# A change to a kernel

A Trainium2 kernel in Tile. Each change is traced through the code before it is run; then its result is given, and at the end why.

## The inputs

From the reference program:

~~~python
D_MODEL = 1024
BATCH = 1
SEQ = 512
DEPTH = 1
GRID_W = 64
HEAD_DIM = 64
N_Q_HEADS = 8
N_KV_HEADS = 2
Q_PER_KV = N_Q_HEADS // N_KV_HEADS
ATTN_WIDTH = N_Q_HEADS * HEAD_DIM
KV_WIDTH = N_KV_HEADS * HEAD_DIM
Q_BLOCK = 128
ROPE_THETA = 10000.0
AXIAL_DIM = HEAD_DIM // 2
SSD_D_INNER = D_MODEL
SSD_HEADDIM = 64
SSD_HEADS = SSD_D_INNER // SSD_HEADDIM
SSD_GROUPS = 2
SSD_HEADS_PER_GROUP = SSD_HEADS // SSD_GROUPS
SSD_STATE = 128
CONV_K = 5
CHUNK = 128
CONV_CH = SSD_D_INNER + 2 * SSD_GROUPS * SSD_STATE
N_BRANCH = 2
D_FF = ((8 * D_MODEL // 3 + 255) // 256) * 256
EPS = 1e-6
IN_SPLITS = (ATTN_WIDTH, KV_WIDTH, KV_WIDTH, SSD_D_INNER, CONV_CH, 2 * SSD_HEADS, N_BRANCH * D_MODEL)
D_IN_PROJ = sum(IN_SPLITS)
kernel_name = "hybrid_gqa_ssd_gated_sandwich_block"
_drawn_inputs = setup_inputs
def setup_inputs(seed: int = 0) -> dict:
    key = jax.random.key(seed)
    ks = jax.random.split(key, 24)
    L = DEPTH
    nrm = lambda k, shape, fan_in: jax.random.normal(k, shape, jnp.float32) * fan_in ** -0.5
    gain = lambda k, shape: 1.0 + 0.05 * jax.random.normal(k, shape, jnp.float32)
    dt0 = jnp.exp(jax.random.uniform(ks[6], (2, L, SSD_HEADS), jnp.float32, math.log(1e-3), math.log(1e-1)))
    dt_bias = dt0 + jnp.log(-jnp.expm1(-dt0))
    a_log = jnp.log(jax.random.uniform(ks[7], (2, L, SSD_HEADS), jnp.float32, 1.0, 16.0))
    return {
        "x": jax.random.normal(ks[0], (BATCH, SEQ, D_MODEL), jnp.float32),
        "w_in": nrm(ks[1], (L, D_MODEL, D_IN_PROJ), D_MODEL),
        "q_norm": gain(ks[2], (L, HEAD_DIM)),
        "k_norm": gain(ks[3], (L, HEAD_DIM)),
        "conv_w": nrm(ks[4], (L, CONV_K, CONV_CH), CONV_K),
        "conv_b": 0.02 * jax.random.normal(ks[5], (L, CONV_CH), jnp.float32),
        "dt_bias_f": dt_bias[0],
        "dt_bias_b": dt_bias[1],
        "a_log_f": a_log[0],
        "a_log_b": a_log[1],
        "d_skip": 1.0 + 0.1 * jax.random.normal(ks[8], (L, SSD_HEADS), jnp.float32),
        "ssd_norm": gain(ks[9], (L, SSD_D_INNER)),
        "w_attn_proj": nrm(ks[10], (L, ATTN_WIDTH, D_MODEL), ATTN_WIDTH),
        "w_ssd_proj": nrm(ks[11], (L, SSD_D_INNER, D_MODEL), SSD_D_INNER),
        "w_out": nrm(ks[12], (L, D_MODEL, D_MODEL), D_MODEL),
        "norm1_pre": gain(ks[13], (L, D_MODEL)),
        "norm1_post": gain(ks[14], (L, D_MODEL)),
        "norm2_pre": gain(ks[15], (L, D_MODEL)),
        "norm2_post": gain(ks[16], (L, D_MODEL)),
        "w_gate_up": nrm(ks[17], (L, D_MODEL, 2 * D_FF), D_MODEL),
        "w_down": nrm(ks[18], (L, D_FF, D_MODEL), D_FF),
    }
def setup_inputs(seed=0):
    import zlib
    import numpy as np
    out = dict(_drawn_inputs(seed))
    spreads = {}
    factors = {'q_norm': 8.0, 'k_norm': 8.0, 'conv_b': 2.845}
    for name, (base, spread) in spreads.items():
        noise = np.random.default_rng([zlib.crc32(name.encode()), seed]).standard_normal(out[name].shape)
        drawn = base * np.exp(spread * noise) if base else spread * noise
        out[name] = __import__('jax').numpy.asarray(drawn.astype(out[name].dtype))
    for name, factor in factors.items():
        out[name] = (out[name] * factor).astype(out[name].dtype)
    return out
~~~

## The kernel

This version passes the check below. Parts that the changes do not touch are left out, as marked.

~~~python
import numpy as np
from contextlib import ExitStack
from itertools import chain
import concourse.bass as bass
import concourse.tile as tile
from concourse import mybir
F32 = mybir.dt.float32
F32R = mybir.dt.float32r
BF16 = mybir.dt.bfloat16
I32 = mybir.dt.int32
U32 = mybir.dt.uint32
AF = mybir.ActivationFunctionType
ALU = mybir.AluOpType
AX = mybir.AxisListType
PSUM = bass.MemoryType.PSUM
DRAM = bass.MemoryType.DRAM
P = 128
D = 1024
S = 512
NT = S // P
KD = D // P
HD = 64
NQ = 8
NKV = 2
DFF = 2816
NF = DFF // P
EPS = 1e-6
NG = 2
XBH = 4
KVH = (0, 1, 3)
RBK = (5, 2)
RK = 5
XAT = (0, 0, 2, 4, 6, 8, 8, 8, 8)
WARM = 9
AHEAD = 2
C_TRIF, C_TRIB, C_ID, C_DEL, C_END = 0, 128, 256, 384, 392
R_DTB, R_AL, R_D, R_QK, R_END = 0, 32, 64, 80, 336
NPLAIN = 3
class Halves:
    def __init__(self, tiles):
        self.tiles = tiles
    def __getitem__(self, at):
        p, c = at
        i = c.start // 512
        return self.tiles[i][p, c.start - 512 * i : c.stop - 512 * i]
class Block:
    def __init__(self, ctx, tc, a, out):
        self.tc, self.nc, self.a, self.out = tc, tc.nc, a, out
        self.V, self.A, self.G, self.T = tc.nc.vector, tc.nc.scalar, tc.nc.gpsimd, tc.nc.tensor
        pool = lambda name, bufs, **kw: ctx.enter_context(tc.tile_pool(name=name, bufs=bufs, **kw))
        self.cp = pool("cp", 1)
        self.tp = pool("tp", 6)
        self.wp = pool("wp", 3)
        self.mp = pool("mp", 1)
        self.early = ExitStack()
        self.bp = self.early.enter_context(tc.tile_pool(name="bp", bufs=4))
        self.sp = self.early.enter_context(tc.tile_pool(name="sp", bufs=1))
        self.pp = pool("pp", 2, space=PSUM)
        self.dp = pool("dp", 1, space=DRAM)
        self.n = 0
        self.wseq, self.wraw, self.wready = self.weights(), [], []
    def nm(self, s):
        self.n += 1
        return f"{s}_{self.n}"
    SLOTS = {"x": 14, "z": 8, "q": 15, "t": 17, "e": 21}
    def slot(self, tag, shape, dt=F32, name="s"):
        pool = self.mp if tag == "t" else self.sp
        return pool.tile([P] + list(shape), dt, tag=tag, name=self.nm(name), bufs=self.SLOTS[tag])
    def const(self, shape, dt=F32, name="c"):
        n = self.nm(name)
        return self.cp.tile(list(shape), dt, tag=n, name=n)
    def tiny(self, n, name="t", dt=F32):
        return self.tp.tile([P, 16], dt, tag=name, name=self.nm(name))[:, :n]
    def ps(self, tag):
        return self.pp.tile([P, 512], F32, tag=tag, name=self.nm(tag))
    def load(self, dst, src):
        self.nc.sync.dma_start(dst, src)
    def weights(self):
        a = self.a
        for k0, kn in ((0, 3), (3, 3), (6, 2)):
            yield a["w_kv"][:, k0 : k0 + kn, :], kn * 288, "v" if k0 == 0 else "g"
        for j in range(12):
            yield a["w_xbc"][j], 1024, "g"
        for n in range(2):
            for i in range(4):
                yield a["w_z"][n, i], 1024, "g"
        for j in range(2 * KD):
            yield a["w_g"][j], 1024, "g"
        for j in range(KD):
            yield a["w_ap"][j], 512, "g"
        for j in range(KD):
            yield a["w_sp"][j], 1024, "g"
        for j in range(KD):
            yield a["w_o"][j], 1024, "gggggvvv"[j]
    def wload(self):
        c = next(self.wseq, None)
        if c is not None:
            src, n, lo = c
            raw = self.wp.tile([P, 1024], F32, tag="raw", name=self.nm("raw"))
            self.load(raw[:, :n], src)
            self.wraw.append((raw, n, lo))
    def wnext(self):
        while len(self.wready) <= AHEAD and self.presplit():
            pass
        return self.wready.pop(0)
    def presplit(self):
        if not self.wraw:
            self.wload()
        if not self.wraw:
            return False
        raw, n, lo = self.wraw.pop(0)
        e = self.V if lo == "v" else self.G
        h, l = (self.wp.tile([P, 1024], F32R, tag=s, name=self.nm(s), bufs=4) for s in ("whi", "wlo"))
        self.A.copy(h[:, :n], raw[:, :n])
        e.tensor_tensor(l[:, :n], raw[:, :n], h[:, :n].bitcast(F32), ALU.subtract)
        self.wready.append((h, l))
        return True
    def square_sum(self, dst, src, scale=1.0):
        j = self.tp.tile([P, 512], BF16, tag="junk", name=self.nm("junk"), bufs=1)
        self.A.activation(j, src, AF.Square, scale=scale, accum_out=dst)
    def row_rstd(self, ss, dst, sqrt=False):
        V = self.V
        s2 = ss.rearrange("p (t i) -> p t i", i=2)
        v = self.tiny(NT, "rv")
        V.tensor_tensor(v, s2[:, :, 0], s2[:, :, 1], ALU.add)
        V.tensor_scalar(v, v, 1.0 / D, EPS, ALU.mult, ALU.add)
        V.tensor_copy(dst, self.rsqrt(v, NT, sqrt))
        diag = self.slot("t", [NT, P], name="diag")
        for t in range(NT):
            V.tensor_scalar(diag[:, t], self.ident, dst[:, t : t + 1], None, ALU.mult)
        return diag.rearrange("p t s -> p (t s)")
    def spread(self, diag, bank, tag):
        p = self.ps(bank)
        self.T.matmul(p, self.ones, diag, start=True, stop=True)
        row = self.slot(tag, [S], name="row")
        self.A.copy(row, p)
        return row
    def mm3(self, o, lh, ll, rh, rl, first, last):
        self.T.matmul(o, ll, rh, start=first, stop=False)
        self.T.matmul(o, lh, rl, start=False, stop=False)
        self.last_mm = self.T.matmul(o, lh, rh, start=False, stop=last)
    def hilo(self, hi, lo, src):
        self.last_hi = self.A.copy(hi, src)
        self.V.tensor_tensor(lo, src, hi.bitcast(F32), ALU.subtract)
    def rsqrt(self, v, n, sqrt=False):
        V = self.V
        nv, y, t = (self.tiny(n, s) for s in ("rn", "ry", "rt"))
        V.tensor_scalar(nv, v, -0.5, None, ALU.mult)
        if sqrt:
            self.last_sqrt = self.A.activation(t, v, AF.Sqrt)
            V.reciprocal(y, t)
        return self.newton(v, nv, y, t, 1 if sqrt else 3)
    def newton(self, v, nv, y, t, steps):
        V = self.V
        if steps > 1:
            yi = y.bitcast(I32)
            V.tensor_scalar(yi, v.bitcast(I32), 1, None, ALU.arith_shift_right)
            V.tensor_scalar(yi, yi, -1, 0x5F3759DF, ALU.mult, ALU.add)
        for _ in range(steps):
            if v.shape[-1] == 1:
                V.tensor_scalar(t, y, y, nv, ALU.mult, ALU.mult)
            else:
                V.tensor_tensor(t, y, y, ALU.mult)
                V.tensor_tensor(t, t, nv, ALU.mult)
            V.scalar_tensor_tensor(y, t, 1.5, y, ALU.add, ALU.mult)
        return y
    def rms_cols(self, halves, sqrt=False, scale=1.0):
        V, A = self.V, self.A
        ss = self.tiny(2, "ss")
        for i, h in enumerate(halves):
            self.square_sum(ss[:, i : i + 1], h, scale)
            if i == 0:
                V.tensor_scalar(ss[:, 0:1], ss[:, 0:1], 1.0 / D, EPS, ALU.mult, ALU.add)
        v = self.tiny(1, "rv")
        V.tensor_scalar(v, ss[:, 1:2], 1.0 / D, ss[:, 0:1], ALU.mult, ALU.add)
        return self.rsqrt(v, 1, sqrt)
    def gain(self, name, tag):
        g = []
        for i in range(2):
            t = self.slot(tag, [512], name="gn")
            self.load(t, self.a[name][i * 512 : i * 512 + 512].partition_broadcast(P))
            g.append(t)
        return g
    def setup(self):
# ... lines 185 to 188 left out
        raws = [self.wp.tile([P, 1024], F32, tag="raw", name=self.nm("raw")) for _ in range(3)]
        raws.append(Halves([self.slot("q", [512], name="raw") for _ in range(2)]))
        wh, wl = ([self.wp.tile([P, 1024], F32R, tag=n, name=self.nm(n), bufs=4) for _ in range(4)] for n in ("whi", "wlo"))
        gcol = self.const([P, KD], name="gcol")
        self.cst = cst = self.const([P, C_END], name="cst")
        self.ident = cst[:, C_ID : C_ID + P]
        half = lambda w, k: w[k // 2][:, k % 2 * 512 : k % 2 * 512 + 512]
        for k in range(KD):
            xT.append(self.slot("t", [S], name="xT"))
            self.load(xT[k], a["xT"][k * P : k * P + P])
            if k == 0:
                self.load(gcol, a["norm1_pre"])
            self.load(half(raws, k), a["w_q"][k // 2, :, k % 2 * 512 : k % 2 * 512 + 512])
            if k == 4:
                self.load(self.ident, a["cst"][:, C_ID : C_ID + P])
            for t, i in xs[XAT[k] : XAT[k + 1]]:
                self.load(x[t][i], a["x"][t * P : t * P + P, i * 512 : i * 512 + 512])
        for _ in range(3):
# ... lines 207 to 211 left out
        with self.tc.manual_schedule(engines=engines):
            V.memset(self.ones, 1.0)
            A.activation(self.tiny(1, "rt"), self.ones[:, 0:1], AF.Sqrt)
            warm = self.ps("sa")
# ... lines 216 to 218 left out
            for k in range(KD):
                xh.append(self.slot("q", [S], F32R, "xh"))
                xl.append(self.slot("x", [S], F32R, "xl"))
                A.mul(xh[k], xT[k], gcol[:, k : k + 1])
                A.copy(half(wh, k), half(raws, k))
                V.scalar_tensor_tensor(xl[k], xT[k], gcol[:, k : k + 1], xh[k].bitcast(F32), ALU.mult, ALU.subtract)
                last = (V if k < 1 else G).tensor_tensor(half(wl, k), half(raws, k), half(wh, k).bitcast(F32), ALU.subtract)
                for t, i in xs[XAT[k] : XAT[k + 1]]:
                    self.square_sum(ss[:, 2 * t + i : 2 * t + i + 1], x[t][i])
                if k == RK:
                    diag = self.row_rstd(ss, self.rstd, sqrt=True)
            rb = self.ps("sa")
            for k in range(KD):
                for t in range(NT):
                    tok = slice(t * P, t * P + P)
                    self.mm3(pq[t], xh[k][:, tok], xl[k][:, tok], half(wh, k), half(wl, k), k == 0, k == KD - 1)
                    if (k, t) == RBK:
                        T.matmul(rb, self.ones, diag, start=True, stop=True)
        self.hT = [[self.bp.tile([P, 4, S], F32R, tag="b8", name=self.nm("hT")) for _ in range(2)] for _ in range(2)]
# ... lines 238 to 240 left out
        for k in range(KD):
# ... lines 242 to 244 left out
            with self.tc.issue_after(first.ins):
                for _ in range(KVH.count(k)):
                    self.presplit()
            if k == XBH:
                self.early_hi = self.last_hi
# ... lines 250 to 268 left out
    def hk(self, T2, k, sl=slice(0, S)):
        return T2[0][k // 4][:, k % 4, sl], T2[1][k // 4][:, k % 4, sl]
    def rope_tables(self):
        V = self.V
        tab = self.slot("t", [2, NT, HD], name="tab")
        self.load(tab, self.a["rope"])
        cos, sin = tab[:, 0], tab[:, 1]
        gq = self.rows[:, R_QK : R_QK + 256].rearrange("p (i d) -> p i d", i=4)
        self.rc = self.slot("t", [2, NT, HD], name="rc")
        self.rs = self.slot("t", [2, NT, HD], name="rs")
        for j, sc in ((0, HD ** -0.5), (1, 1.0)):
            for dst, tab, gi in ((self.rc, cos, 2 * j), (self.rs, sin, 2 * j + 1)):
                V.scalar_tensor_tensor(dst[:, j], tab, sc, gq[:, gi].unsqueeze(1).to_broadcast([P, NT, HD]), ALU.mult, ALU.mult)
        self.qT = []
        self.kT = [[self.slot("q", [S], F32R, "kT") for _ in range(2)] for _ in range(NKV)]
    def head_squares(self, src, i):
        sq = self.slot("t", [512], name="sq")
        self.A.activation(sq, src, AF.Square)
        self.V.tensor_reduce(self.hr[0][:, 8 * i : 8 * i + 8], self.hv(sq), AX.X, ALU.add)
    def head_rstd(self):
        ss, nv, y, t = self.hr
        self.V.tensor_scalar(ss, ss, 1.0 / HD, EPS, ALU.mult, ALU.add)
        self.V.tensor_scalar(nv, ss, -0.5, None, ALU.mult)
        self.newton(ss, nv, y, t, 3)
        self.hr = y
    def head_rope(self, src, cos, sin, nh):
        n = nh * HD
        h3 = lambda z: z.rearrange("p (h d) -> p h d", h=nh)
        v5 = lambda z: z.rearrange("p (h e b d) -> p h e b d", h=nh, e=2, b=2)
        b1, b2 = self.slot("t", [n], name="b1"), self.slot("t", [n], name="b2")
        for b in range(2):
            self.G.tensor_tensor(v5(b2)[:, :, :, b], v5(src)[:, :, :, 1 - b], sin(b), ALU.mult)
        self.V.tensor_tensor(h3(b1), h3(src), cos, ALU.mult)
        return b1, b2
    def head_norm(self, b1, b2, nh, r):
        h = b1.rearrange("p (h d) -> p h d", h=nh)
        self.V.tensor_tensor(b1, b1, b2, ALU.add)
        self.V.tensor_tensor(h, h, r.unsqueeze(2).to_broadcast([P, nh, HD]), ALU.mult)
        return h
    def trr(self, dst, src):
        self.T.transpose(dst.bitcast(F32R), src, self.identr)
    def qrope(self, q, t):
        tab = self.rs[:, 0, t].rearrange("p (e b d) -> p e b d", e=2, b=2)
        bb = self.head_rope(q, self.rc[:, 0, t].unsqueeze(1).to_broadcast([P, NQ, HD]),
                            lambda b: tab[:, :, b].unsqueeze(1).to_broadcast([P, NQ, 2, 16]), NQ)
        yield
        r = self.head_norm(*bb, NQ, self.hr[:, 8 * t : 8 * t + 8])
        for i in range(2):
            st = self.slot("t", [4, 2, HD], F32R, "stq")
            self.hilo(st[:, :, 0], st[:, :, 1], r[:, 4 * i : 4 * i + 4])
            self.stq[t].append(st)
        yield
    def q_transposed(self, h):
        p = self.ps("sb")
        for t in range(NT):
            self.trr(p[:, t * P : t * P + P], self.stq[t][h // 4][:, h % 4].rearrange("p e d -> p (e d)"))
        qT = self.slot("q", [S], F32R, "qT")
        (self.A.copy if h % 2 else self.V.tensor_copy)(qT, p)
        self.qT.append(qT)
    def kvproj(self):
        V, A, T, a = self.V, self.A, self.T, self.a
        w = []
        for k0, kn in ((0, 3), (3, 3), (6, 2)):
            with self.tc.issue_after(self.early_hi.ins):
                h, l = self.wnext()
            for k in range(kn):
                w.append((h[:, k * 288 : k * 288 + 288], l[:, k * 288 : k * 288 + 288]))
        self.vt = self.const([P, NT, NKV * HD], name="vt")
        self.dtr = self.const([P, NT, 32], name="dtr")
        kk = self.slot("t", [NT, NKV * HD], name="k")
        pks = [self.ps(tag) for tag in ("sb", "sb", "sa", "sa")]
        for k in range(KD):
            for t, pk in enumerate(pks):
                hh, hl = self.hk(self.hT, k, slice(t * P, t * P + P))
                self.mm3(pk[:, :288], hh, hl, *w[k], k == 0, k == KD - 1)
        for t, pk in enumerate(pks):
            A.copy(kk[:, t], pk[:, :128])
            A.copy(self.vt[:, t], pk[:, 128:256])
            V.tensor_tensor(self.dtr[:, t], pk[:, 256:288], self.rows[:, R_DTB : R_DTB + 32], ALU.add)
        return kk
    def krope(self, kk):
        V, A = self.V, self.A
# ... lines 351 to 353 left out
        s5 = sin.rearrange("p t g (e b d) -> p (t g) e b d", e=2, b=2)
        bb = self.head_rope(kk.rearrange("p t d -> p (t d)"), cos.rearrange("p t g d -> p (t g) d"),
                            lambda b: s5[:, :, :, b], NT * NKV)
        yield
        r = self.head_norm(*bb, NT * NKV, self.hr[:, 32:40])
        for half in range(2):
            st = [self.slot("t", [4, 2, HD], F32R, "stk") for _ in range(2)]
            src = r[:, 4 * half : 4 * half + 4].unsqueeze(2).to_broadcast([P, 4, 2, HD])
            A.copy(st[0], src)
            V.tensor_tensor(st[1], src, st[0].bitcast(F32), ALU.subtract)
            self.stk.append(st)
        yield
    def k_transposed(self, half):
        V, A = self.V, self.A
        for e in range(2):
            p = self.ps("sb")
            for i in range(4):
                self.trr(p[:, i * P : i * P + P], self.stk[half][e][:, i].rearrange("p e d -> p (e d)"))
            p4 = p.rearrange("p (t g s) -> p t g s", t=2, g=2)
            for g in range(NKV):
                dst = self.kT[g][e][:, half * 256 : half * 256 + 256].rearrange("p (t s) -> p t s", t=2)
                (A.copy if g else V.tensor_copy)(dst, p4[:, :, g])
    def decays(self):
        V, A, T = self.V, self.A, self.T
        new = lambda name: self.const([P, NT, 32], name=name)
        packs = []
        def tmp(name):
            i = len(packs) % 4
            if i == 0:
                packs.append(self.slot("t", [4, NT, 32], name="dk"))
            else:
                packs.append(packs[-1])
            return packs[-1][:, i]
        x = self.dtr
        ax, u, w, d, m, ln = (tmp(n) for n in ("ax", "u", "w", "d", "m", "ln"))
        V.tensor_single_scalar(ax, x, -1.0, ALU.mult)
        V.tensor_tensor(ax, ax, x, ALU.max)
        A.activation(u, ax, AF.Exp, scale=-1.0)
        V.tensor_single_scalar(w, u, 1.0, ALU.add)
        A.activation(ln, w, AF.Ln)
        V.tensor_single_scalar(d, w, 1.0, ALU.subtract)
        V.tensor_single_scalar(m, d, 0.0, ALU.is_equal)
        V.tensor_tensor(d, d, m, ALU.add)
        V.reciprocal(d, d)
        V.tensor_tensor(ln, ln, u, ALU.mult)
        V.tensor_tensor(ln, ln, d, ALU.mult)
        V.tensor_tensor(m, m, u, ALU.mult)
        V.tensor_tensor(ln, ln, m, ALU.add)
        self.dt = dt = new("dt")
        V.scalar_tensor_tensor(dt, x, 0.0, ln, ALU.max, ALU.add)
        ea = self.rows[:, R_AL : R_AL + 32]
        with self.tc.issue_after(self.last_silu.ins):
            A.activation(ea, ea, AF.Exp)
        v = tmp("v")
        V.tensor_single_scalar(v, dt, 1e-37, ALU.max)
        A.activation(v, v, AF.Ln)
        adt = tmp("adt")
        V.scalar_tensor_tensor(adt, dt, -1.0, ea.unsqueeze(1).to_broadcast([P, NT, 32]), ALU.mult, ALU.mult)
        af, ab = (z.rearrange("p (c h) -> p c h", c=NT) for z in (tmp("ab").rearrange("p c h -> p (c h)")[:, i : i + 64] for i in (0, 64)))
        V.tensor_copy(af, adt[:, :, 0:16])
        V.tensor_copy(ab, adt[:, :, 16:32])
        f2 = lambda z: z.rearrange("p c h -> p (c h)")
        yield
        p = self.ps("sc")
        T.matmul(p[:, 0:64], self.cst[:, C_TRIF : C_TRIF + P], f2(af), start=True, stop=True)
        T.matmul(p[:, 64:128], self.cst[:, C_TRIB : C_TRIB + P], f2(ab), start=True, stop=True)
        T.matmul(p[:, 128:256], self.ones, f2(adt), start=True, stop=True)
        fg, tot = tmp("fg"), tmp("tot")
        V.tensor_copy(fg[:, :, 0:16], p[:, 0:64].rearrange("p (c h) -> p c h", c=NT))
        V.tensor_copy(fg[:, :, 16:32], p[:, 64:128].rearrange("p (c h) -> p c h", c=NT))
        V.tensor_copy(f2(tot), p[:, 128:256])
        self.ecs, self.dec, self.wst = new("ecs"), new("dec"), new("wst")
        A.activation(self.ecs, fg, AF.Exp)
        A.activation(self.dec, tot, AF.Exp)
        V.tensor_tensor(tot, tot, fg, ALU.subtract)
        A.activation(self.wst, tot, AF.Exp)
        V.tensor_tensor(self.wst, self.wst, dt, ALU.mult)
        V.tensor_tensor(v, v, fg, ALU.subtract)
        stl = self.slot("t", [NT, 32, 4], F32R, "stl")
        str_ = self.slot("t", [NT, 32, 4], F32R, "str")
        one = self.ones.rearrange("p (a b) -> p a b", a=NT)
        for st, src, j, o in ((stl, v, 2, 0), (str_, fg, 0, 2)):
            V.tensor_copy(st[:, :, :, j], src)
            V.tensor_tensor(st[:, :, :, j + 1], src, st[:, :, :, j].bitcast(F32), ALU.subtract)
            V.tensor_copy(st[:, :, :, o], one)
            V.tensor_copy(st[:, :, :, o + 1], one)
        self.lT = self.const([P, NT, P], F32R, "lT")
        self.rT = self.const([P, NT, P], F32R, "rT")
        yield
        for st, dst in ((stl, self.lT), (str_, self.rT)):
            p = self.ps("sc")
            for c in range(NT):
                T.transpose(p[:, c * P : c * P + P].bitcast(F32R), st[:, c].rearrange("p r j -> p (r j)"), self.identr)
            A.copy(dst, p.rearrange("p (c s) -> p c s", c=NT))
        yield
    def xbc(self, qs, kk):
        V, A, T, a = self.V, self.A, self.T, self.a
        self.xs = [[self.slot("x", [512], name="xs") for _ in range(2)] for _ in range(NT)]
        self.Bt, self.BT, self.CT = [], [], []
        self.stk, self.stq = [], [[] for _ in range(NT)]
        def heads():
            self.head_squares(kk.rearrange("p t d -> p (t d)"), NT)
            self.head_rstd()
        k, q = self.krope(kk), [self.qrope(qs[t], t) for t in range(NT)]
        go = lambda g: lambda: next(g)
        tasks = {0: [heads], 1: [go(k)], 2: [go(k), go(q[0])], 3: [go(q[0]), go(q[1])], 4: [go(q[1]), go(q[2])],
                 5: [go(q[2]), go(q[3])], 6: [go(q[3])]}
        xt = lambda half, c: lambda: self.x_transposed(half, u, c)
        kt = lambda half: lambda: self.k_transposed(half)
        bt = lambda g: lambda: self.b_transposed(u[8 + g])
        qt = lambda h: lambda: self.q_transposed(h)
        inner = {4: ([kt(0)], [kt(1)]), 5: ([xt(0, 0), xt(0, 1)], [xt(0, 2), xt(0, 3)]), 7: ([], [qt(0)]), 8: ([qt(1)], [qt(2)]),
                 9: ([xt(1, 0), xt(1, 1)], [xt(1, 2), xt(1, 3)]), 10: ([bt(0), qt(3)], [qt(4), qt(5)]), 11: ([bt(1), qt(6)], [qt(7)])}
        u = []
        def silu():
            self.last_silu = A.activation(u[-1], u[-1], AF.Silu)
            if len(u) > 8:
                (self.BT if len(u) < 11 else self.CT).append(u[-1])
        engines = {getattr(mybir.EngineType, n) for n in ("PE", "Activation", "DVE", "Pool")}
        with self.tc.manual_schedule(engines=engines):
            for j in range(12):
                wh, wl = self.wnext()
                p = self.ps(("mm", "sc")[j // 2 % 2])
                first, second = inner.get(j, ([], []))
                self.chan_major(p, wh, wl, self.hT, ks=range(4), last=False)
                for f in first:
                    f()
                self.chan_major(p, wh, wl, self.hT, ks=range(4, KD), first=False)
                for f in second:
                    f()
                un = self.slot("z" if j < 8 else "x", [S], name="u")
                A.activation(un, p, AF.Identity, bias=self.cw[:, j, 5:6], scale=self.cw[:, j, 2:3])
                if u:
                    silu()
                u.append(un)
                for k, lo_o, n, lo_i in ((0, 2, S - 2, 0), (1, 1, S - 1, 0), (3, 0, S - 1, 1), (4, 0, S - 2, 2)):
                    V.scalar_tensor_tensor(un[:, lo_o : lo_o + n], p[:, lo_i : lo_i + n], self.cw[:, j, k : k + 1],
                                           un[:, lo_o : lo_o + n], ALU.mult, ALU.add)
                for f in tasks.get(j, ()):
                    f()
            silu()
    def x_transposed(self, half, u, c):
        p = self.ps("sa")
        for i in range(4):
            self.T.transpose(p[:, i * P : i * P + P], u[4 * half + i][:, c * P : c * P + P], self.ident)
        self.A.copy(self.xs[c][half], p)
    def b_transposed(self, u):
        p = self.ps("sa")
        for c in range(NT):
            self.T.transpose(p[:, c * P : c * P + P], u[:, c * P : c * P + P], self.ident)
        b = self.slot("x", [NT, P], name="Bt")
        self.A.copy(b, p.rearrange("p (c n) -> p c n", c=NT))
        self.Bt.append(b)
    def chan_major(self, p, wh, wl, hT, sl=slice(0, S), ks=range(KD), first=True, last=True):
        ks = list(ks)
        for k in ks:
            hh, hl = self.hk(hT, k, sl)
            c = slice(k * P, k * P + P)
            self.mm3(p[:, sl], wh[:, c], wl[:, c], hh, hl, first and k == ks[0], last and k == ks[-1])
    def zproj(self):
        self.z = [[None, None] for _ in range(NT)]
        for n in range(2):
            w = [self.wnext() for _ in range(4)]
            for t in range(NT):
                p = self.ps("mm")
                for k in range(KD):
                    hh, hl = self.hk(self.hT, k, slice(t * P, t * P + P))
                    wh, wl = w[k // 2]
                    c = slice((k % 2) * 512, (k % 2) * 512 + 512)
                    self.mm3(p, hh, hl, wh[:, c], wl[:, c], k == 0, k == KD - 1)
                z = self.slot("z", [512], name="z")
                self.A.copy(z, p)
                self.z[t][n] = z
                yield 5.2
    def softmax_rows(self, h):
        V, A, T = self.V, self.A, self.T
        g = h // (NQ // NKV)
        prs = []
        for t in range(NT):
            ps = self.ps("sa")
            q = self.qT[h][:, t * P : t * P + P]
            T.matmul(ps, q, self.kT[g][1], start=True, stop=False)
            self.last_score = T.matmul(ps, q, self.kT[g][0], start=False, stop=True)
            nmax = self.tiny(1, "nmax")
            V.tensor_reduce(nmax, ps, AX.X, ALU.max, negate=True)
            pr = self.slot("t", [512], name="pr")
            sm = self.tiny(1, "sm")
            self.last_exp = A.activation(pr, ps, AF.Exp, bias=nmax, accum_out=sm)
            rc = self.tiny(1, "rc")
            V.reciprocal(rc, sm)
            V.tensor_scalar(pr, pr, rc, None, ALU.mult)
            prs.append(pr)
        return prs
    def transpose_probs(self, prs):
        pt = []
        for k in range(NT):
            pp = self.ps("sb")
            for t in range(NT):
                self.T.transpose(pp[:, t * P : t * P + P], prs[t][:, k * P : k * P + P], self.ident)
            d = self.slot("t", [S], name="pt")
            (self.A.copy if k % 2 else self.V.tensor_copy)(d, pp)
            pt.append(d)
        return pt
    def attention(self, decays):
        self.aT = []
        prs, pts = {0: self.softmax_rows(0)}, {}
        for h in range(NQ):
            if h + 1 < NQ:
                prs[h + 1] = self.softmax_rows(h + 1)
            if h in (1, 3):
                with self.tc.issue_after(self.last_score.ins):
                    next(decays)
            yield 1.7
            pts[h] = self.transpose_probs(prs.pop(h))
            yield 1.8
            if h % 2:
                po = self.ps("sc")
                for k in range(NT):
                    for i in range(2):
                        g = (h - 1 + i) // (NQ // NKV)
                        self.T.matmul(po[i * HD : i * HD + HD, :], self.vt[:, k, g * HD : g * HD + HD], pts[h - 1 + i][k],
                                      start=k == 0, stop=k == NT - 1)
                hi, lo = self.slot("q", [S], F32R, "aTh"), self.slot("q", [S], F32R, "aTl")
                self.hilo(hi, lo, po)
                self.aT.append((hi, lo))
                yield 3.7
    def attn_proj(self):
        self.at = []
        for j in range(KD):
            wh, wl = self.wnext()
            p = self.ps("mm")
            for k in range(4):
                c = slice(k * P, k * P + P)
                self.mm3(p, wh[:, c], wl[:, c], *self.aT[k], k == 0, k == 3)
            at = self.slot("t", [S], name="at")
            self.A.copy(at, p)
            self.at.append(at)
    def spill(self, p):
        st = self.tp.tile([P, S], F32, tag="spill", name=self.nm("spill"), bufs=2)
        self.A.copy(st, p)
        n = self.nm("spd")
        d = self.dp.tile([P, S], F32, tag=n, name=n)
        self.load(d, st)
        return d
    def gates(self, js):
        for j in js:
            wh, wl = self.wnext()
            p = self.ps("mm")
            self.chan_major(p, wh, wl, self.hT)
            self.g_d[j] = self.spill(p)
            yield 5.2
    @staticmethod
    def hv(t):
        return t.rearrange("p (h d) -> p h d", h=8)
    def bch(self, t, c, d, g):
        return t[:, c, d * 16 + g * 8 : d * 16 + g * 8 + 8].unsqueeze(2).to_broadcast([P, 8, HD])
    def step(self, H, c, d, g):
        xw = self.slot("t", [512], name="xw")
        self.V.tensor_tensor(self.hv(xw), self.hv(self.xs[c][g]), self.bch(self.wst, c, d, g), ALU.mult)
        p = self.ps("sb")
        self.T.matmul(p, self.Bt[g][:, c], xw, start=True, stop=True)
        n = self.slot("t", [512], name="H")
        if H is None:
            self.A.copy(n, p)
        else:
            self.G.tensor_tensor(self.hv(n), self.hv(H), self.bch(self.dec, c, d, g), ALU.mult)
            self.V.tensor_tensor(n, n, p, ALU.add)
        return n
    def ssd_pre(self, c, g):
        V, A, T = self.V, self.A, self.T
        cc = slice(c * P, c * P + P)
        pcb = self.ps("sb")
# ... lines 626 to 635 left out
    def ssd_decay(self, c, g, b, cb):
        V, A, T = self.V, self.A, self.T
# ... lines 638 to 643 left out
        pf, pb = self.ps("sa"), self.ps("sa")
# ... lines 645 to 647 left out
        E = self.slot("t", [4, P], name="E")
# ... lines 649 to 653 left out
    def ssd_combine(self, c, g, yd, dcol, H):
        V, G, T = self.V, self.G, self.T
# ... lines 656 to 660 left out
            po = self.ps("sb")
# ... lines 662 to 668 left out
    def ssd(self):
        V, T = self.V, self.T
# ... lines 671 to 673 left out
        for c in range(NT - 1, 0, -1):
            for g in range(2):
                hb[c - 1][g] = self.step(hb[c][g], c, 1, g)
                yield 0.9
        hf = [None, None]
        units = [(c, g, b) for c in range(NT) for g in range(2) for b in range(2)]
        pre, E = {}, {}
        def ahead(i):
            if i < len(units):
                c, g, b = units[i]
                if b == 0:
                    pre[c, g] = self.ssd_pre(c, g)
                E[i] = self.ssd_decay(c, g, b, pre[c, g][0])
        ahead(0)
        for i, (c, g, b) in enumerate(units):
            ahead(i + 1)
            if b == 0:
                yd = self.ps("sc")
            for j in range(4):
                h = 4 * b + j
                T.matmul(yd[:, h * HD : h * HD + HD], E[i][:, j], self.xs[c][g][:, h * HD : h * HD + HD], start=True, stop=True)
            yield 1.6
            if b == 1:
                self.ssd_combine(c, g, yd, pre[c, g][1], (hf[g], hb[c][g]))
                yield 1.7
                if c < NT - 1:
                    hf[g] = self.step(hf[g], c, 0, g)
                    yield 0.9
                if g == 1:
                    for i2 in range(2):
                        self.square_sum(self.zss[:, 2 * c + i2 : 2 * c + i2 + 1], self.z[c][i2])
    def ssd_transposed(self):
        self.yT = [[self.bp.tile([P, 4, S], F32R, tag="b8", name=self.nm("yT")) for _ in range(2)] for _ in range(2)]
        for k in range(KD):
            p = self.ps(("sa", "sb")[k // 2 % 2])
            for c in range(NT):
                self.T.transpose(p[:, c * P : c * P + P], self.z[c][k // 4][:, (k % 4) * P : (k % 4) * P + P], self.ident)
            hi, lo = self.hk(self.yT, k)
            g = self.gssd[:, k : k + 1]
            self.A.mul(hi, p, g)
            self.V.scalar_tensor_tensor(lo, p, g, hi.bitcast(F32), ALU.mult, ALU.subtract)
    def y_rstd(self):
        diag = self.row_rstd(self.zss, self.rstd)
        self.ry = self.spread(diag, "sb", "t")
    def mix(self):
        V, A, G = self.V, self.A, self.G
        self.mT = []
        for j in range(KD):
            wh, wl = self.wnext()
            p = self.ps(("mm", "sc")[j % 2])
            self.chan_major(p, wh, wl, self.yT)
# ... lines 725 to 740 left out
    def banks8(self):
        return [[self.ps(tag) for _ in range(2)] for tag in ("sa", "sb", "mm", "sc")]
    def token_major8(self, nk, ntail, lhs, epilogue):
        po = self.banks8()
        w = []
        def one(k, t, n):
            hh, hl = lhs(k)
            wh, wl = w[k]
            tok, c = slice(t * P, t * P + P), slice(n * 512, n * 512 + 512)
            self.mm3(po[t][n], hh[:, tok], hl[:, tok], wh[:, c], wl[:, c], k == 0, k == nk - 1)
        for k in range(nk):
            w.append(self.wnext())
            if k < nk - ntail:
                for t in range(NT):
# ... lines 755 to 765 left out
    def out_proj(self):
        V, A, G, T = self.V, self.A, self.G, self.T
        self.h2T = [[self.sp.tile([P, 4, S], F32R, tag="h", name=self.nm("h2T"), bufs=4) for _ in range(2)] for _ in range(2)]
        half = lambda i, t: [x[i][:, :, t * 256 : t * 256 + 256] for x in self.h2T]
        self.blk = {"A11": half(0, 0), "A12": half(1, 0), "A22": half(1, 1)}
        for n in ("R1", "R2", "R3", "R4"):
            self.blk[n] = [self.sp.tile([P, 4, 256], F32R, tag="R", name=self.nm(n), bufs=8) for _ in range(2)]
# ... lines 773 to 777 left out
            ps = [self.ps(("sa", "sb", "mm", "sc")[t]) for _ in range(2)]
# ... lines 779 to 803 left out
        def epilogue(t, po):
# ... lines 805 to 814 left out
            d = self.dp.tile([P, D], F32, tag=n, name=n)
# ... lines 816 to 826 left out
    def product(self, dst, w, a, start):
        ah, al = self.blk[a]
        for k in range(4):
            c = slice(k * P, k * P + P)
            for i, (x, y) in enumerate(((w[1][:, c], ah), (w[0][:, c], al), (w[0][:, c], ah))):
                self.T.matmul(dst, x, y[:, k], start=start and k == 0 and i == 0, stop=k == 3 and i == 2, skip_group_check=True)
    def ffn(self, blocks2, blocks3, combine):
        V, A, G = self.V, self.A, self.G
        self.act = []
        def raws(j):
            raw = [self.wp.tile([P, 1024], F32, tag="raw", name=self.nm("raw")) for _ in range(2)]
            for i in range(2):
                self.load(raw[i], self.a["w_gu"][j, :, 2 * i : 2 * i + 2, :])
            return raw
        def prepare_plain(j):
            w = {}
            raw = raws(j)
            for n, (i, c) in {"B11": (0, 0), "B12": (0, 1), "B21": (1, 1), "B22": (1, 0)}.items():
                w[n] = hi, lo = [self.slot("t", [512], F32R, s) for s in ("ph", "pl")]
                A.copy(hi, raw[i][:, c * 512 : c * 512 + 512])
                V.tensor_tensor(lo, raw[i][:, c * 512 : c * 512 + 512], hi.bitcast(F32), ALU.subtract)
            return w
        def plainly(p, w, u, sl):
            for i in range(2):
                wh, wl = w[f"B{i + 1}{u + 1}"]
                for k in range(4):
                    c = slice(k * P, k * P + P)
                    self.mm3(p[:, sl], wh[:, c], wl[:, c], self.h2T[0][i][:, k, sl], self.h2T[1][i][:, k, sl],
                             i == 0 and k == 0, i == 1 and k == 3)
        def prepare(j):
            wgu = self.a["w_gu"][j]
            raw = self.wp.tile([P, 1024], F32, tag="raw", name=self.nm("raw"))
            b11 = self.slot("e", [512], name="b11")
            p13 = self.wp.tile([P, 1024], F32, tag="raw", name=self.nm("raw"))
# ... lines 861 to 866 left out
            def split(src, dst, lo):
                A.copy(dst[0], src)
                lo.tensor_tensor(dst[1], src, dst[0].bitcast(F32), ALU.subtract)
            w["B11"] = [self.slot("e", [512], F32R, "b11") for _ in range(2)]
            wide = [[self.wp.tile([P, 1024], F32R, tag=s, name=self.nm(s), bufs=4) for s in ("whi", "wlo")] for _ in range(3)]
# ... lines 872 to 883 left out
        def activate(j, up, sign, g):
            V.tensor_tensor(g, g, rb, ALU.mult)
            A.activation(g, g, AF.Silu)
            act = self.slot("t" if j < self.SLOTS["t"] else "e", [S], name="act")
            V.scalar_tensor_tensor(act, up, sign, g, ALU.mult, ALU.mult)
            self.act.append(act)
        def finish(j, w, u, x7, pw, g):
            self.product(u[:, :256], w["P1"], "R1", False)
            up = self.slot("e", [512], name="up")
            A.copy(up[:, :256], pw[:, :256])
            V.tensor_tensor(up[:, :256], up[:, :256], u[:, :256], ALU.add)
            V.tensor_tensor(up[:, 256:], x7, u[:, :256], ALU.add)
            activate(j, up, -1.0, g)
# ... lines 897 to 899 left out
            ps = [self.ps("sa" if j == 0 else "sb") for _ in range(2)]
# ... lines 901 to 919 left out
                ps = [self.ps("sa") for _ in range(2)]
# ... lines 921 to 924 left out
            A.activation(g, g, AF.Silu)
            act = self.slot("t", [S], name="act")
            V.tensor_tensor(act, g, ps[1], ALU.mult)
            self.act.append(act)
        for j in range(NPLAIN, NF):
            with self.tc.issue_after(last_hi.ins):
                w = prepare(j)
            v, u = self.ps("sb"), self.ps("sa")
            self.product(v[:, :256], w["B21"], "A12", True)
            self.product(u[:, :256], w["B11"], "A11", True)
            if late:
                finish(*late)
            g = self.slot("e", [512], name="g")
            A.copy(g[:, :256], v[:, :256])
            V.tensor_tensor(g[:, :256], g[:, :256], u[:, :256], ALU.add)
            px, pw = self.ps("sc"), self.ps("mm")
            self.product(px[:, :256], w["P3"], "R3", True)
            x7 = self.slot("e", [256], name="x7")
            A.copy(x7, px[:, :256])
            self.product(pw[:, :256], w["B22"], "R4", True)
            self.product(u[:, :256], w["P2"], "R2", False)
            self.product(px[:, :256], w["P4"], "A22", False)
            A.copy(g[:, 256:], px[:, :256])
            V.tensor_tensor(g[:, 256:], g[:, 256:], u[:, :256], ALU.add)
            late = (j, w, u, x7, pw, g)
        finish(*late)
    def down(self):
        V, A = self.V, self.A
        g = self.gain("norm2_post", "e")
        self.wseq = ((self.a["w_dn"][j], 1024, "v") for j in range(NF))
        split = {}
        def lhs(k):
            for i in range(k // 2 * 2, min(k // 2 * 2 + 4, NF), 2):
                if i not in split:
                    split[i] = hi, lo = [self.sp.tile([P, 2, S], F32R, tag="R", name=self.nm(n), bufs=8) for n in ("ach", "acl")]
                    for e in range(2):
                        A.copy(hi[:, e], self.act[i + e])
                        V.tensor_tensor(lo[:, e], self.act[i + e], hi[:, e].bitcast(F32), ALU.subtract)
            return [h[:, k % 2] for h in split[k // 2 * 2]]
        def epilogue(t, po):
            x = [self.slot("e", [512], name="x2") for _ in range(2)]
            for i in range(2):
                self.load(x[i], self.x2_d[t][:, i * 512 : i * 512 + 512])
            m = [self.slot("e", [512], name="o") for _ in range(2)]
            r2 = self.rstd[:, t : t + 1]
            r = self.rms_cols(po, sqrt=True, scale=r2)
            V.tensor_tensor(r, r, r2, ALU.mult)
            for i in range(2):
                V.tensor_tensor(m[i], po[i], g[i], ALU.mult)
            for i in range(2):
                V.scalar_tensor_tensor(m[i], m[i], r, x[i], ALU.mult, ALU.add)
                self.load(self.out[t * P : t * P + P, i * 512 : i * 512 + 512], m[i])
        self.token_major8(NF, 4, lhs, epilogue)
    @staticmethod
    def weave(main, main_us, fill, fill_us):
        done = at = 0.0
        for us in main:
            at += us
            while done / fill_us < at / main_us:
                n = next(fill, None)
                if n is None:
                    break
                done += n
        for _ in fill:
            pass
    def run(self):
        qs = self.setup()
        self.rope_tables()
        self.xbc(qs, self.kvproj())
        self.g_d = [None] * (2 * KD)
        fill = chain(self.zproj(), self.gates(range(NG)))
        decays = self.decays()
        next(decays)
        self.weave(self.attention(decays), 46.0, fill, 5.2 * (8 + NG))
        with self.tc.issue_after(self.last_exp.ins):
            for z in self.z:
                for i in range(2):
                    self.A.activation(z[i], z[i], AF.Silu)
        self.weave(self.ssd(), 41.0, self.gates(range(NG, 2 * KD)), 5.2 * (2 * KD - NG))
        self.ssd_transposed()
        self.attn_proj()
        self.mix()
        self.early.close()
        with self.tc.tile_pool(name="lp", bufs=1, reuse_waits="tile") as self.sp:
            self.feed_forward()
    def feed_forward(self):
        with self.tc.manual_schedule(engines={mybir.EngineType.PE}):
            self.ffn(*self.out_proj())
        self.down()
def shape_constants():
    i = np.arange(P)
    c = np.zeros((P, C_END), np.float32)
    c[:, C_TRIF : C_TRIF + P] = i[:, None] <= i[None, :]
    c[:, C_TRIB : C_TRIB + P] = i[:, None] >= i[None, :]
    c[:, C_ID : C_ID + P] = i[:, None] == i[None, :]
    c[:, C_DEL : C_DEL + 8] = ((i[:, None] % 64) // 4) % 8 == np.arange(8)[None, :]
    return c
def rope_tables():
    f = np.float32
    half = HD // 2
    inv = f(10000.0) ** (-np.arange(0, half, 2, dtype=f) / f(half))
    tok = np.arange(S)
    ang = [(tok // 64).astype(f)[:, None] * inv[None], (tok % 64).astype(f)[:, None] * inv[None]]
    cos = np.concatenate([np.cos(ang[0])] * 2 + [np.cos(ang[1])] * 2, 1)
    sin = np.concatenate([-np.sin(ang[0]), np.sin(ang[0]), -np.sin(ang[1]), np.sin(ang[1])], 1)
    lay = lambda tab: tab.reshape(NT, P, HD).transpose(1, 0, 2)
    return np.stack([lay(cos), lay(sin)], 1).astype(f)
def lay_out(inputs):
    g = {n: np.asarray(v)[0] for n, v in inputs.items()}
    w = g["w_in"]
    q, kv, z, xbc, dt, gt = (w[:, s] for s in (slice(0, 512), slice(512, 768), slice(768, 1792), slice(1792, 3328),
                                               slice(3328, 3360), slice(3360, 5408)))
    def rows(m, n, kk):
        K, N = m.shape
        return m.reshape(K // (P * kk), kk, P, N // n, n).transpose(3, 0, 2, 1, 4).reshape(N // n, K // (P * kk), P, kk * n)
    def pairs(m):
        gt, up = m[:NF], m[NF:]
        return np.stack([gt[..., :512], up[..., :512], up[..., 512:], gt[..., 512:]], 2)
    swap = np.arange(HD).reshape(2, 2, 16)[:, ::-1].reshape(HD)
    r = [g["dt_bias_f"], g["dt_bias_b"], g["a_log_f"], g["a_log_b"], g["d_skip"],
         g["q_norm"], g["q_norm"][swap], g["k_norm"], g["k_norm"][swap]]
    conv = np.concatenate([g["conv_w"], g["conv_b"][None]], 0)
    o = {
        "x": g["x"],
        "cst": shape_constants(),
        "rope": rope_tables(),
        "rows": np.concatenate(r),
        "conv": conv.reshape(6, 12, P).transpose(2, 1, 0),
        "w_q": rows(q, 512, 2)[0],
        "w_kv": np.concatenate([kv, dt], 1).reshape(KD, P, 288).transpose(1, 0, 2),
        "w_xbc": rows(xbc, P, KD)[:, 0],
        "w_z": rows(z, 512, 2),
        "w_g": rows(gt, P, KD)[:, 0],
        "w_ap": rows(g["w_attn_proj"], P, 4)[:, 0],
        "w_sp": rows(g["w_ssd_proj"], P, KD)[:, 0],
        "w_o": g["w_out"].reshape(KD, P, D),
        "w_gu": pairs(rows(g["w_gate_up"], P, KD)[:, 0]),
        "w_dn": g["w_down"].reshape(NF, P, D),
    }
    o["xT"] = g["x"].T
    for n in ("norm1_pre", "ssd_norm"):
        o[n] = g[n].reshape(KD, P).T
# ... lines 1067 to 1069 left out
def kernel(**inputs):
# ... lines 1071 to 1074 left out
    for n, v in lay_out(inputs).items():
        arrays[f"in_{n}"] = v
        a[n] = nc.dram_tensor(f"in_{n}", v.shape, mybir.dt.from_np(v.dtype), kind="ExternalInput").ap()
    out = nc.dram_tensor("out_0", (S, D), F32, kind="ExternalOutput").ap()
# ... lines 1079 to 1083 left out
~~~

## The check

Each version is built for the chip and then run in the instruction-level simulator with its race detector on. The run must end, and the outputs must be finite and agree with the reference within bounds. A version can fail by a data race, a semaphore race, a deadlock, NaN or inf, wrong values, a read of memory that it has not written, or a refusal by the build. The simulator fills memory that was never written with NaN and refuses most reads of bytes that still belong to an earlier tile. Tile gives a tile its slot at its first write; tiles of one tag take their slots in the order in which the code first writes them, while other ready work may be reordered; a deadlock over slots is found when the kernel is built.

## Change 1, to the kernel above

~~~diff
--- before.py
+++ after.py
@@ -99,8 +99,8 @@
             raw = self.wp.tile([P, 1024], F32, tag="raw", name=self.nm("raw"))
             self.load(raw[:, :n], src)
             self.wraw.append((raw, n, lo))
-    def wnext(self):
-        while len(self.wready) <= AHEAD and self.presplit():
+    def wnext(self, ahead=AHEAD):
+        while len(self.wready) <= ahead and self.presplit():
             pass
         return self.wready.pop(0)
     def presplit(self):
@@ -446,7 +446,7 @@
                 T.transpose(p[:, c * P : c * P + P].bitcast(F32R), st[:, c].rearrange("p r j -> p (r j)"), self.identr)
             A.copy(dst, p.rearrange("p (c s) -> p c s", c=NT))
         yield
-    def xbc(self, qs, kk):
+    def xbc(self, qs, kk, z):
         V, A, T, a = self.V, self.A, self.T, self.a
         self.xs = [[self.slot("x", [512], name="xs") for _ in range(2)] for _ in range(NT)]
         self.Bt, self.BT, self.CT = [], [], []
@@ -462,8 +462,9 @@
         kt = lambda half: lambda: self.k_transposed(half)
         bt = lambda g: lambda: self.b_transposed(u[8 + g])
         qt = lambda h: lambda: self.q_transposed(h)
-        inner = {4: ([kt(0)], [kt(1)]), 5: ([xt(0, 0), xt(0, 1)], [xt(0, 2), xt(0, 3)]), 7: ([], [qt(0)]), 8: ([qt(1)], [qt(2)]),
-                 9: ([xt(1, 0), xt(1, 1)], [xt(1, 2), xt(1, 3)]), 10: ([bt(0), qt(3)], [qt(4), qt(5)]), 11: ([bt(1), qt(6)], [qt(7)])}
+        inner = {5: ([], [kt(0)]), 6: ([kt(1)], [xt(0, 0), xt(0, 1)]), 7: ([xt(0, 2), xt(0, 3)], []), 9: ([qt(0)], [qt(1)]),
+                 10: ([xt(1, 0), xt(1, 1)], [xt(1, 2), xt(1, 3)]), 11: ([qt(2), qt(3)], [bt(0)]),
+                 12: ([qt(4), qt(5)], [bt(1)]), 13: ([qt(6), qt(7)], [])}
         u = []
         def silu():
             self.last_silu = A.activation(u[-1], u[-1], AF.Silu)
@@ -492,6 +493,11 @@
                 for f in tasks.get(j, ()):
                     f()
             silu()
+            for j in (12, 13):
+                for half in inner[j]:
+                    next(z)
+                    for f in half:
+                        f()
     def x_transposed(self, half, u, c):
         p = self.ps("sa")
         for i in range(4):
@@ -513,7 +519,7 @@
     def zproj(self):
         self.z = [[None, None] for _ in range(NT)]
         for n in range(2):
-            w = [self.wnext() for _ in range(4)]
+            w = [self.wnext(3 - i) for i in range(4)]
             for t in range(NT):
                 p = self.ps("mm")
                 for k in range(KD):
@@ -521,10 +527,12 @@
                     wh, wl = w[k // 2]
                     c = slice((k % 2) * 512, (k % 2) * 512 + 512)
                     self.mm3(p, hh, hl, wh[:, c], wl[:, c], k == 0, k == KD - 1)
+                    if k == 3:
+                        yield 2.6
                 z = self.slot("z", [512], name="z")
                 self.A.copy(z, p)
                 self.z[t][n] = z
-                yield 5.2
+                yield 2.6
     def softmax_rows(self, h):
         V, A, T = self.V, self.A, self.T
         g = h // (NQ // NKV)
@@ -990,12 +998,13 @@
     def run(self):
         qs = self.setup()
         self.rope_tables()
-        self.xbc(qs, self.kvproj())
+        z = self.zproj()
+        self.xbc(qs, self.kvproj(), z)
         self.g_d = [None] * (2 * KD)
-        fill = chain(self.zproj(), self.gates(range(NG)))
+        fill = chain(z, self.gates(range(NG)))
         decays = self.decays()
         next(decays)
-        self.weave(self.attention(decays), 46.0, fill, 5.2 * (8 + NG))
+        self.weave(self.attention(decays), 46.0, fill, 5.2 * (6 + NG))
         with self.tc.issue_after(self.last_exp.ins):
             for z in self.z:
                 for i in range(2):
~~~

### Trace

1. The hunks, in order.
   - `wnext` gains `ahead=AHEAD`, which sets how many "whi"/"wlo" tiles (4 slots each) are split before a pop.
   - `xbc` takes a third argument `z`, a generator.
   - `inner` is rewritten: `k_transposed`, `x_transposed`, `q_transposed` and `b_transposed` move later, to keys 5 to 13. This touches PSUM tags "sa" and "sb", and SBUF tags "q", "x", "t" and "z".
   - After the last `silu()`, j = 12 and 13 alternate `next(z)` with those functions, inside `manual_schedule` for PE, Activation, DVE and Pool. This touches PSUM "mm" and SBUF "z", "raw", "whi" and "wlo".
   - `zproj` calls `wnext(3 - i)` and yields twice per tile.
   - `run` builds `z` first, passes it on, chains the rest of it, and sets the fill weight to `5.2 * (6 + NG)`.

2. `wnext`: does the new sequence keep four weight tiles usable at once? At j = 11 the default leaves three ready (x11, z0, z1), and the pop leaves z0 and z1. At the first `next(z)`, `wnext(3)` runs `presplit` while `len(self.wready) <= 3`, which adds z2 and z3, and then pops z0. `wnext(2)` sees 3 ready, `wnext(1)` sees 2 and `wnext(0)` sees 1, so none of them splits. Exactly z0..z3 exist.
   With 4 slots, z2 takes the slot of x10 and z3 that of x11. The readers of both are the `chan_major` calls of j = 10 and 11, written before the first `next(z)`.

3. Would the old calls have mattered here? Four default calls would also split z4 and z5, whose slots belong to z0 and z1. With Activation in program order, the copy into z4 would stand ahead of the copy of the projection and wait for matmuls of all four t. The new counts avoid that cycle: nothing past z3 is split inside the block.

4. The second half, n = 1: `wready` is empty, so `wnext(3)` splits z4..z7 into the slots of z0..z3. This code is reached after all four t of n = 0 have been written, outside the manual block. `gates` then starts with an empty list, and the default splits g0, g1 and g2 into the slots of z4, z5 and z6, whose matmuls also precede. The order of `wseq` (kv 3, xbc 12, z 8, gates) is kept, because `kvproj()` is evaluated before `xbc` runs and `zproj` does nothing until the first `next`.

5. "raw", 3 slots: z2 and z3 each load through `wload`, then are read by `A.copy` and the Pool subtract. The Pool operands are all SBUF (`raw`, `h`, `l`), which is legal since only PSUM is closed to it. Any earlier raw is released by copies and subtracts standing earlier in the same engine orders. Closed.

6. How many `next(z)` run in the block, and where does the generator stop? j = 12 has two halves and j = 13 has two, so four in all. Trip 1: t = 0, k = 0..3, yield 2.6. Trip 2: k = 4..7, copy to `z[0][0]`, yield. Trips 3 and 4 do the same for t = 1. The block ends with no accumulation open. `fill` then has six tiles left of the eight, matching `6 + NG`. `for z in self.z` later rebinds a name that `chain` no longer needs, and `weave` drains the rest by `for _ in fill`.

7. PSUM: `pp` has two banks for each of four tags. xbc uses "mm" for j = 0, 1, 4, 5, 8, 9 and "sc" for the others. The first z tile takes the "mm" bank of j = 8, the second that of j = 9. Their readers are the Identity activation and four DVE conv steps of those trips, written earlier.
   Between trips 1 and 2 stand `qt(4)` and `qt(5)`, which write "sb"; `bt(1)` writes "sa". Does a start flag there clear the open z group? The Trainium skill's PSUM page limits the clear to the bank holding the output, and these are different banks. The split groups continue with `k == 0` false, so the sum accumulates. In `weave` an open "mm" group meets attention on "sa", "sb" and "sc" only, and `gates` follows z in the same chain.

8. Do the moved functions find their inputs?
   - `kt(0)` and `kt(1)` at j = 5 and 6 read `self.stk`, filled by the second `go(k)` in `tasks[2]`.
   - `xt(0, ·)` at j = 6 and 7 reads u[0..3]. At the start of j = 6, silu has been applied through u[4].
   - `xt(1, ·)` at j = 10 reads u[4..7]; silu has reached u[8].
   - `bt(0)` in the second half of j = 11 reads u[8], whose silu is issued in j = 9. `bt(1)` reads u[9], whose silu is issued in j = 10.
   - `qt(0)` at j = 9 needs all `stq`; the last is written in `tasks[6]`.
   Each semaphore for these is Tile's own, and the producers precede in code.

9. Order of lists: `qT` is appended 0,1 (j = 9), 2,3 (11), 4,5 (12), 6,7 (13); `Bt` gets 0 then 1. Every half and every c of `xs` is covered once, and every h once. No call from the old table is missing: two kt, eight xt, eight qt, two bt.

10. Tag "t", 17 slots, since `stk` lives longer. At the end of `tasks[4]`: rc, rs, 4 stk, 4 stq, and b1/b2 of q1 and q2 make 14 at most, tiles of setup (partly left out) not counted. In `tasks[5]`: rc, rs, 2 stk, up to 6 stq, and two pairs of b make 14 again, tiles of setup again not counted. In `tasks[6]`: stq reaches 8, stk is gone. After that no "t" tile is first written before `decays`, by when `qt(7)` has been written, so stq can be freed.
    `krope` is partly left out, but its temporaries come in `tasks[1]`, before this growth.

11. Tag "x", 14 slots: 8 xs, 4 u from j = 8 to 11, 2 Bt make exactly 14. Nothing among them needs another's release, so the changed first-write order cannot lock. Earlier "x" tiles such as `xl` are read by the setup matmuls printed before xbc.

12. Tag "q", 15: kT 4 plus qT 8 is 12. `qs` tiles, whatever their memory (setup is partly left out), have their last read in `head_rope`, done for q3 in `tasks[5]`. kT is first written at j = 5 inner, later than before, so fewer `qs` remain then. qT starts at j = 9, after all of them.

13. Tag "z", 8: u[0..7] fill it. `z[0][0]` and `z[1][0]` are written by Activation at j = 12 and 13. `xt(0, 3)` (j = 7) ends u[0..3] and `xt(1, 3)` (j = 10) ends u[4..7]. PE transposes stand before the z matmuls, so the wait is satisfiable. `x_transposed` has no later reader of those u.

14. Program order on four engines: can they form a cycle? The Activation order near the end is silu(u11), split z2 and z3, odd qT copy (5), z copy, Bt copy, odd qT copy (7), z copy. Each waits on PE work written before it. PE's first z half waits for z0 and z1 only; the second waits for z2 and z3, whose splits precede on Activation and Pool. DVE's even qT copies wait on earlier transposes. The loads are on Sync and need only earlier raw releases. No back edge appears.

15. `hT` is read by z after xbc as before; "b8" is reused by `yT` only after the drained fill, so ordering comes from tile tracking. Operands of the half-split matmuls are the same slices. `wh, wl = w[k // 2]` survives the yield, being reassigned every k.

16. Weighing: the riskiest new access is the split of z3 inside the ordered block, which reuses the slot of x11. It is closed by `w = [self.wnext(3 - i) for i in range(4)]`, first reached after the j loop. The z slots are closed by step 13. No fault was found; what remains is scheduling in unseen parts and the builder's slot search. The forecast is a pass.

Verdict before the run: it passes the check (chance of passing: 86 in 100).

### Result

The version passed the check.

## Why change 1 passed

A near version deadlocked:

~~~text
DeadlockException: Deadlock detected!
Tile whi_248_1242 (needed by I-1244, InstTensorCopy from kernel.py::114) is waiting for a slot of tag 'whi' of pool 'wp' (bufs=4); all of that tag's slots are held by whi_222_1108, whi_231_1170, whi_242_1230, whi_245_1236.
Tile raw_385_1699 (needed by I-1700, InstDMACopy from kernel.py::77) is waiting for a slot of tag 'raw' of pool 'wp' (bufs=3); all of that tag's slots are held by raw_247_1240, raw_250_1246, raw_382_1693.
Tile sb_264_1320 (needed by I-1321, InstMatmult from kernel.py::309) is waiting for a slot of tag 'sb' of pool 'pp' (bufs=2); all of that tag's slots are held by sb_256_1272, sb_262_1313.
[cut]
~~~

From that version to this one:

~~~diff
--- before.py
+++ after.py
@@ -100,6 +100,6 @@
             self.load(raw[:, :n], src)
             self.wraw.append((raw, n, lo))
-    def wnext(self):
-        while len(self.wready) <= AHEAD and self.presplit():
+    def wnext(self, ahead=AHEAD):
+        while len(self.wready) <= ahead and self.presplit():
             pass
         return self.wready.pop(0)
@@ -520,5 +520,5 @@
         self.z = [[None, None] for _ in range(NT)]
         for n in range(2):
-            w = [self.wnext() for _ in range(4)]
+            w = [self.wnext(3 - i) for i in range(4)]
             for t in range(NT):
                 p = self.ps("mm")
~~~

The easiest place to break is the weight split inside the ordered block. Tags "whi" and "wlo" have 4 slots each. After the j = 11 pop, z0 and z1 are ready. `w = [self.wnext(3 - i) for i in range(4)]` adds z2 and z3 and stops, so all four fit. The slots of z2 and z3 come from x10 and x11, whose matmuls are written earlier.

The near version's four default calls also split z4 and z5. Counting `nm` calls back from the message, whi_222, 231, 242 and 245 are z0 to z3, and whi_248 is z4, wanted by the `self.A.copy(h[:, :n], raw[:, :n])` I-1244. z0 is freed only after the matmuls of all four t, two of which follow the block. By the same count sb_256 belongs to `qt(5)`, whose Activation copy stands behind I-1244, and sb_264 to `qt(7)`, whose transpose PE reaches with t = 1 unfinished; t = 2 needs an "mm" bank, and that of t = 0 waits for the copy of the projection, behind I-1244 too. So Activation waits for PE and PE for Activation. The message does not say why sb_262 is held. The deciding rule, a slot held until its last reader in an imposed engine order, comes from the code and the message.

On a chip. No chip run of this version is shown, and a pass in the simulator leaves that open.

The trace in hindsight. The forecast was right. Steps 2 and 3 decided it: step 2 counted "Exactly z0..z3", and step 3 named the wait of z4's copy that the near version then met. The engine order in step 14, the 14 "x" tiles in step 11 and the 12 "q" tiles in step 12 hold against the printed lines. Steps 10, 11 and 12 lean on krope and setup, partly left out; the result settles that their slots suffice in the build. It also settles, for the simulator, the z groups left open across a yield in step 7.

To carry over. When a generator that prefetches weights is moved into a block with fixed engine order, count the tiles it splits before its first consumer against the tag's slots. If one more split needs a slot whose last reader comes later on another engine, check whether that engine in turn waits for work queued behind the split.
